# A change to a kernel

A Trainium2 kernel in raw Bass. Each change is traced through the code before it is run; then its result is given, and at the end why.

## The inputs

From the reference program:

~~~python
D_MODEL = 1024
BATCH = 1
SEQ = 1024
DEPTH = 1
DEC_BATCH = 8
DEC_SEQ = 4
PAST_LEN = 256
PAGE_SIZE = 128
SSM_WIDTH = D_MODEL // 2
SSM_GROUP_CH = 16
N_SSM_GROUPS = SSM_WIDTH // SSM_GROUP_CH
SSM_STATE = 64
HEAD_DIM = 64
HEADS_PER_GROUP = D_MODEL // 256
WINDOWS = (128, 512, 2048)
DILATIONS = (1, 4, 16)
N_ATTN_GROUPS = len(WINDOWS)
ATTN_QKV_WIDTH = N_ATTN_GROUPS * HEADS_PER_GROUP * HEAD_DIM
ATTN_OUT_WIDTH = HEADS_PER_GROUP * HEAD_DIM
IN_PROJ_WIDTH = SSM_WIDTH + 3 * ATTN_QKV_WIDTH
N_EXPERT_GROUPS = 4
EXPERTS_PER_GROUP = 8
N_EXPERTS = N_EXPERT_GROUPS * EXPERTS_PER_GROUP
TOP_K_IN_GROUP = 2
EXPERT_FF = D_MODEL // 4
RMS_EPS = 1e-6
NEG_INF = -1e30
kernel_name = "hybrid_s5_dilated_attn_hmoe_step"
~~~

The reference program's inputs, by name, type and shape:

~~~text
x_prompt: float32 [1, 1024, 1024]
x_sample: float32 [8, 4, 1024]
cache_k_w128: float32 [1, 8, 128, 4, 64]
cache_v_w128: float32 [1, 8, 128, 4, 64]
cache_k_w512: float32 [1, 8, 256, 4, 64]
cache_v_w512: float32 [1, 8, 256, 4, 64]
cache_k_w2048: float32 [1, 8, 256, 4, 64]
cache_v_w2048: float32 [1, 8, 256, 4, 64]
state_ssm_re: float32 [1, 8, 32, 64]
state_ssm_im: float32 [1, 8, 32, 64]
c_prompt: float32 [1, 1024]
c_sample: float32 [8, 1024]
w_ada: float32 [1, 1024, 6144]
b_ada: float32 [1, 6144]
g_norm_mix: float32 [1, 1024]
g_norm_ffn: float32 [1, 1024]
g_final: float32 [1024]
w_in: float32 [1, 1024, 2816]
ssm_a_re: float32 [1, 32, 64]
ssm_a_im: float32 [1, 32, 64]
ssm_b_re: float32 [1, 32, 64, 16]
ssm_b_im: float32 [1, 32, 64, 16]
ssm_c_re: float32 [1, 32, 16, 64]
ssm_c_im: float32 [1, 32, 16, 64]
ssm_log_step: float32 [1, 32]
ssm_d: float32 [1, 512]
w_glu: float32 [1, 512, 512]
w_br_ssm: float32 [1, 512, 1024]
w_br_attn: float32 [1, 256, 1024]
w_mgate: float32 [1, 1024, 2048]
b_mgate: float32 [1, 2048]
w_out: float32 [1, 1024, 1024]
w_router_grp: float32 [1, 1024, 4]
b_router_grp: float32 [1, 4]
w_router_exp: float32 [1, 1024, 32]
b_router_exp: float32 [1, 32]
w_exp_gate: float32 [1, 32, 1024, 256]
w_exp_up: float32 [1, 32, 1024, 256]
w_exp_down: float32 [1, 32, 256, 1024]
~~~

## The kernel

This version passes the check below. Parts that the changes do not touch are left out, as marked.

~~~python
import math
from contextlib import ExitStack
import numpy as np
import concourse.bass as bass
from concourse import mybir
ALU = mybir.AluOpType
ACT = mybir.ActivationFunctionType
AX = mybir.AxisListType
F32 = mybir.dt.float32
I32 = mybir.dt.int32
U32 = mybir.dt.uint32
P = 128
D = 1024
KT = D // P
SEQ = 1024
DEC_B, DEC_T = 8, 4
NS = DEC_B * DEC_T
N = SEQ + NS
TT = SEQ // P
NT = TT + 1
CH = 3
CW = N // CH
HEADS, HD = 4, 64
GROUPS = 3
DIL = (1, 4, 16)
WIN = (128, 512, 2048)
PAST = 256
SSM_W, SSM_G, SSM_C, SSM_S = 512, 32, 16, 64
SP2 = SSM_G // 2
L = 8
# ... lines 31 to 35 left out
ROUNDS = sum(CAP) // P
OVB = 25
# ... lines 38 to 50 left out
        self.sem, self.n = sem, 0
    def step(self, eng, ins):
        self.n += 1
        ins.then_inc(self.sem, 1)
        eng.wait_ge(self.sem, self.n)
def build(nc, I, O, scratch):
    ctx = ExitStack()
    with ctx:
        def sb(name, shape, dt=F32, stack=ctx):
            return stack.enter_context(nc.sbuf_tensor(name, shape, dt))
        front_sems = []
        def sem(name):
            if front_sems is not None:
                s = nc.alloc_semaphore(name)
                front_sems.append(s)
                return s
            return ctx.enter_context(nc.semaphore(name))
# ... lines 68 to 72 left out
        prm_t = sb("prm_t", [P, 80])
# ... lines 74 to 79 left out
        u_rows = sb("u_rows", [P, SSM_G, L, SSM_C])
# ... lines 81 to 84 left out
        ht3 = h_t[:, :].rearrange("p (k n) -> p k n", k=KT)
        psum = ctx.enter_context(nc.psum_tensor("psum", [P, 8, 512], F32))
        bank = [psum[:, i, :] for i in range(8)]
# ... lines 88 to 135 left out
        with ExitStack() as st:
# ... lines 137 to 159 left out
            with nc.Block() as block:
# ... lines 161 to 187 left out
                def _(pool):
# ... lines 189 to 195 left out
                    for n, (g, t) in enumerate(k_jobs):
                        pool.wait_ge(s_kt_ev, n + 1)
                        if t < TT:
                            lo = t - (TT - min(WIN[g], SEQ) // P)
# ... lines 200 to 337 left out
                def _(act):
# ... lines 339 to 352 left out
                    for e, u in enumerate(units):
                        if u[0] != "x" and units[e - 1][0] == "x":
# ... lines 355 to 357 left out
                            for k in range(1, KT, 2):
                                nc.scalar.activation(ht3[:, k, 0:SEQ], ht3[:, k, 0:SEQ], ACT.Identity,
                                                     bias=mod_t[:, k, 0:1], scale=gain1[:, k, 0:1]).then_inc(s_hma, 1)
# ... lines 361 to 517 left out
        OB = 4
# ... lines 519 to 525 left out
        with ExitStack() as st:
# ... lines 527 to 530 left out
            with nc.Block() as block:
# ... lines 532 to 561 left out
                def _(pe):
                    def scores(u):
# ... lines 564 to 566 left out
                        for h in range(HEADS):
                            par, k2 = h % 2, h // 2
                            lo = HD * par
# ... lines 570 to 580 left out
                    def turn_probs(u):
# ... lines 582 to 590 left out
                    def values(u):
                        g, t = att[u]
                        if u >= 2:
                            pe.wait_ge(s_o, u - 1)
                        for kb in range(nkb[u]):
                            wait_pt_copied(pe, kb_before[u] + kb)
                        prev = t - 1 if g == 0 else t - 4
                        for h in range(HEADS):
                            slot = 2 * (h % 2) + h // 2
                            for kb in range(nkb[u]):
                                tile = t if kb == nkb[u] - 1 else prev
                                m = nc.tensor.matmul(bank[6 + u % 2][:, h * HD:(h + 1) * HD], pt_sb[:, u % 2, kb, slot, :],
                                                     v_rows[:, g, tile, h * HD:(h + 1) * HD],
                                                     start=(kb == 0), stop=(kb == nkb[u] - 1))
                        m.then_inc(s_pv, 1)
# ... lines 606 to 641 left out
                def _(act):
                    A = nc.scalar
                    for i in range(NU + 2):
                        if i < NU:
# ... lines 646 to 649 left out
                            for s in range(HEADS):
                                h = 2 * (s % 2) + s // 2
                                m = A.activation(p_sb[:, i % 2, s, 0:w], s_sb[:, i % 2, s, 0:w], ACT.Exp,
                                                 bias=o_sb[:, i % OB, h, HD:HD + 1], scale=1.0,
# ... lines 654 to 691 left out
        ys = ring_f[0:DEC_B, 4096:6144].rearrange("p (i n r c) -> p i n r c", i=DEC_T, n=SP2, r=2)
        ca_re = big[:, 2112:4160].rearrange("p (n i c) -> p n i c", n=SP2, i=L)
        ca_im = big[:, 4160:6208].rearrange("p (n i c) -> p n i c", n=SP2, i=L)
        ba_re = ring_f[:, 4096:6144].rearrange("p (n i c) -> p n i c", n=SP2, i=L)
        ba_im = ring_f[:, 6144:8192].rearrange("p (n i c) -> p n i c", n=SP2, i=L)
# ... lines 697 to 699 left out
        PI1 = 6.28125
        PI2 = float(np.float32(np.round((TWO_PI - PI1) * 2 ** 20) / 2 ** 20))
# ... lines 702 to 711 stand in the diff
        s_kc, s_vc = [sem(f"cache_k{g}_loaded") for g in range(GROUPS)], [sem(f"cache_v{g}_loaded") for g in range(GROUPS)]
        s_ktp, s_kte = sem("cache_k_t_in_psum"), sem("cache_k_t_copied")
# ... lines 714 to 718 left out
        s_clr, s_all, s_dif, s_ex, s_mrg = (sem("merge_cleared"), sem("merge_rows_loaded"), sem("max_differences"),
                                            sem("max_factors"), sem("merged"))
        s_atp, s_ate = sem("attn_t_in_psum"), sem("attn_t_copied")
        s_dve3, s_pool3 = sem("dve_chain3"), sem("pool_chain3")
        s_pl, s_bl, s_cl, s_hl = sem("ssm_params_loaded"), sem("ssm_b_loaded"), sem("ssm_c_loaded"), sem("ssm_h0_loaded")
        s_dtr, s_pt4, s_ct4 = sem("step_rows_ready"), sem("params_in_psum"), sem("c_in_psum")
        s_a1, s_a2, s_a3, s_a4 = sem("dt_ready"), sem("exponents_ready"), sem("magnitudes_ready"), sem("angles_ready")
        s_a5 = sem("sines_ready")
        s_pw, s_cah, s_ca = sem("powers_ready"), sem("c_ready"), sem("ca_ready")
        s_qp = sem("query_pairs_ready")
        s_gu, s_gc, s_gst = sem("gate_unit_in_psum"), sem("gate_unit_ready"), [sem(f"gate_unit_stored{i}") for i in range(GB)]
        kt_banks = [(g, i) for g in range(GROUPS) for i in range(8 * 2 * DK[g] // 512)]
        kt_before = [sum(1 for b in kt_banks if b[0] < g) for g in range(GROUPS + 1)]
# ... lines 732 to 739 stand in the diff
        with ExitStack() as st:
            tmp_e = big[:, 0:1024].rearrange("p (n c) -> p n c", n=SP2)
            b_raw = big[:, 1024:1536].rearrange("p (i n c) -> p i n c", i=2, n=SP2)
            rp = big[:, 1536:1792].rearrange("p (i j n) -> p i j n", i=2, j=L)
# ... lines 744 to 747 left out
            g_sb = sb("gate_units", [P, GB, CW], stack=st)
# ... lines 749 to 761 left out
            MERGE = ((kct, 0, 5), (kc, 5, NT))
            merge = [x[:, 0:(t1 - t0) * 792].rearrange("p (t g h d) -> p t g h d", t=t1 - t0, g=GROUPS, h=HEADS) for x, t0, t1 in MERGE]
# ... lines 764 to 766 left out
            with nc.Block() as block:
                @block.sync
                def _(sp):
                    def load_cache(src, dst, s, g):
                        rows = src[0].rearrange("n s h d -> n s (h d)")
# ... lines 772 to 781 left out
                    for i, nm_ in enumerate(("ssm_b_re", "ssm_b_im")):
                        for r in range(2):
                            sp.dma_start(b_raw[64 * r:64 * r + 64, i, :, :],
                                         I[nm_][0].rearrange("(n r) s c -> r s n c", r=2)[r]).then_inc(s_bl, 16)
                    for i, nm_ in enumerate(("ssm_c_re", "ssm_c_im")):
                        for n in range(SP2):
                            sp.dma_start(c_rows4[16 * (n % 8):16 * (n % 8) + 16, 2 * i + n // 8, :].rearrange("c (r s) -> c r s", r=2),
                                         I[nm_][0, 2 * n:2 * n + 2].rearrange("r c s -> c r s")).then_inc(s_cl, 16)
                    for i, nm_ in enumerate(("state_ssm_re", "state_ssm_im")):
                        sp.dma_start(h_rows4[:, i, :], I[nm_][0].rearrange("b (n r) s -> (b n) (r s)", r=2)).then_inc(s_hl, 16)
                    for g in range(GROUPS):
# ... lines 793 to 798 left out
                        if g:
                            sp.wait_ge(s_or, g)
                            for h in range(HEADS):
                                sp.dma_start(scratch["att_rows"][SEQ:N, g - 1, h, :], d_sb[h * NS:(h + 1) * NS, :]).then_inc(s_ost, 16)
                    sp.wait_ge(s_or, GROUPS)
                    for h in range(HEADS):
                        sp.dma_start(scratch["att_rows"][SEQ:N, GROUPS - 1, h, :], d_sb[h * NS:(h + 1) * NS, :]).then_inc(s_ost, 16)
                    sp.wait_ge(s_clr, 1)
                    for m_, (_, t0, t1) in zip(merge, MERGE):
                        t1 = min(t1, TT)
                        sp.dma_start(m_[:, 0:t1 - t0].rearrange("p t g h d -> p t (g h d)"),
                                     scratch["att_rows"][t0 * P:t1 * P].rearrange("(t p) g h d -> p t (g h d)", p=P)).then_inc(s_all, 16)
                    sp.wait_ge(s_ost, 64 * GROUPS)
# ... lines 812 to 823 stand in the diff
                    pi = pw[:, 1, 1:L + 1, :].rearrange("p i n -> p n i").unsqueeze(3).to_broadcast(sh)
                    cr, nci = (cc[:, i, :, :].unsqueeze(2).to_broadcast(sh) for i in range(2))
                    tmp = e_im.rearrange("p n (i c) -> p n i c", i=L)
# ... lines 827 to 831 left out
                    G.tensor_tensor(ca_im, tmp, ca_im, ALU.subtract).then_inc(s_ca, 1)
                @block.tensor
                def _(pe):
                    T_ = nc.tensor
                    done = [0]
                    def fill(step):
                        for u in range(done[0], done[0] + FILL[step]):
# ... lines 839 to 842 left out
                            w_ = ring[:, b % 2, :].rearrange("p (k c) -> p k c", k=KT)
# ... lines 844 to 928 left out
                def _(dve):
                    V = nc.vector
                    c = Counted(s_dve3)
                    def tt(out, a, b, op):
                        c.step(dve, V.tensor_tensor(out, a, b, op))
                    def cmul(o_re, o_im, a_re_, a_im_, b_re_, b_im_, tmp):
                        tt(o_re, a_re_, b_re_, ALU.mult)
                        tt(tmp, a_im_, b_im_, ALU.mult)
                        tt(o_re, o_re, tmp, ALU.subtract)
                        tt(o_im, a_re_, b_im_, ALU.mult)
                        tt(tmp, a_im_, b_re_, ALU.mult)
                        tt(o_im, o_im, tmp, ALU.add)
# ... lines 941 to 947 left out
                    lr, li, dt = pc[:, 0:16], pc[:, 16:32], sm[:, 2, :]
                    tt(sm[:, 3, :], lr, dt, ALU.mult)
                    tt(sm[:, 4, :], li, dt, ALU.mult)
                    dve.sem_inc(s_a3, 1)
# ... lines 952 to 959 left out
                    c.step(dve, V.tensor_scalar(sm[:, 9, :], sm[:, 9, :], -1.0, math.pi / 2, ALU.mult, ALU.add))
                    dve.sem_inc(s_a3, 1)
                    dve.wait_ge(s_ct4, 1)
                    c.step(dve, V.tensor_copy(cc[:, 0, :, :], bank[0][:, 0:256].rearrange("p (n c) -> p n c", c=SSM_C)))
                    c.step(dve, V.tensor_scalar(cc[:, 1, :, :], bank[0][:, 256:512].rearrange("p (n c) -> p n c", c=SSM_C), -1.0, None, ALU.mult))
# ... lines 965 to 1013 stand in the diff
                    for g in range(GROUPS):
# ... lines 1015 to 1031 left out
                            dve.wait_ge(s_ost, 64 * g)
                        V.tensor_reduce(d_sb[:, HD:HD + 1], s2[:, 0:wd], AX.X, ALU.max, negate=True).then_inc(s_nx, 1)
# ... lines 1034 to 1044 stand in the diff
                        dst = (sm[:, k, :], sm[:, 14 + k, :])
                        tt(dst[0], src[0], src[0], ALU.mult)
                        tt(tp[:, 0:16], src[1], src[1], ALU.mult)
                        tt(dst[0], dst[0], tp[:, 0:16], ALU.subtract)
# ... lines 1049 to 1054 left out
                    while w < NCH:
                        sh = [P, SP2, w]
# ... lines 1057 to 1067 left out
                    lo, tm = tot[0], tot[1]
# ... lines 1069 to 1073 left out
                    dve.sem_inc(s_dif, 1)
# ... lines 1075 to 1088 left out
                    dve.sem_inc(s_mrg, 1)
# ... lines 1090 to 1094 left out
                def _(act):
                    A = nc.scalar
                    done = [0]
                    def finish(step):
                        for u in range(done[0], done[0] + FILL[step]):
# ... lines 1100 to 1111 stand in the diff
                    finish("start")
                    finish("params")
                    act.wait_ge(s_a1, 1)
                    A.activation(sm[:, 2, :], pc[:, 32:48], ACT.Exp).then_inc(s_a2, 1)
                    act.wait_ge(s_a3, 1)
                    A.activation(sm[:, 5, :], sm[:, 3, :], ACT.Exp).then_inc(s_a4, 1)
                    A.activation(sm[:, 6, :], sm[:, 3, :], ACT.Exp, scale=float(L)).then_inc(s_a4, 1)
                    act.wait_ge(s_a3, 2)
                    A.activation(sm[:, 8, :], sm[:, 4, :], ACT.Sin).then_inc(s_a5, 1)
                    A.activation(sm[:, 7, :], sm[:, 9, :], ACT.Sin).then_inc(s_a5, 1)
                    finish("c_h0")
                    for g in range(GROUPS):
# ... lines 1124 to 1132 left out
                        A.activation(o2[:, :], bank[2][0:HD, 0:P], ACT.Copy).then_inc(s_oa, 1)
# ... lines 1134 to 1137 left out
                    A.activation(small[1][:, :, :, :], small[0][:, :, :, :], ACT.Exp, scale=-1.0).then_inc(s_ex, 1)
# ... lines 1139 to 1143 left out
        s_ut, s_ue, s_ust = sem("u_t_in_psum"), sem("u_t_copied"), sem("u_sample_t_in_psum")
        s_wt, s_we, s_v, s_ve = sem("inject_t_in_psum"), sem("inject_copied"), sem("injected_in_psum"), sem("injected_copied")
        s_x, s_y, s_ye, s_ys, s_yse = (sem("states_ready"), sem("y_in_psum"), sem("y_activated"), sem("y_sample_in_psum"),
                                       sem("y_sample_activated"))
        s_yt, s_yte = sem("y_t_in_psum"), sem("y_t_copied")
# ... lines 1149 to 1176 stand in the diff
                    sp.wait_ge(s_fxe, 1)
                    for i, nm_ in enumerate(("p_re", "p_im")):
                        sp.dma_start(O[nm_][0, 0].rearrange("(n r) s -> n (r s)", r=2), f_out[0:SP2, i, :]).then_inc(s_fo, 16)
# ... lines 1180 to 1185 stand in the diff
                    G.memset(us.rearrange("p g j c -> p (g j c)"), 0.0).then_inc(s_usz, 1)
                    G.memset(toe.rearrange("p g c -> p (g c)"), 0.0).then_inc(s_tz, 1)
# ... lines 1188 to 1193 stand in the diff
                    act.wait_ge(s_ust, 1)
                    A.activation(u_t[:, :, NCH:NCH + 16], bank[2].rearrange("p (g c) -> p g c", c=16), ACT.Copy).then_inc(s_ue, 1)
                    for i in range(8):
# ... lines 1197 to 1202 stand in the diff
                        if n >= 2:
                            act.wait_ge(s_v, n - 1)
                        A.activation(w_sb[:, n % 2, :, :], bank[4 + n % 2][:, 0:2 * P].rearrange("p (i c) -> p i c", i=2), ACT.Copy).then_inc(s_we, 1)
                    copy_w(0)
                    for n in range(SP2):
                        if n + 1 < SP2:
                            copy_w(n + 1)
                        act.wait_ge(s_v, n + 1)
                        src = bank[6 + n % 2]
# ... lines 1212 to 1218 stand in the diff
                            m = A.activation(y_rows[:, :, 4 * q:4 * q + 4, r, :].rearrange("p i n c -> p n i c"),
# ... lines 1220 to 1229 stand in the diff
                            act.wait_ge(s_gle, i - 1)
                        A.activation(sig[:, (i % 2) * CW:(i % 2 + 1) * CW], bank[i % 2][:, 0:CW], ACT.Sigmoid).then_inc(s_gs, 1)
# ... lines 1232 to 1237 stand in the diff
                        for j in range(4):
                            m = T_.transpose(bank[i % 2][:, j * P:(j + 1) * P],
                                             u_rows[:, 4 * i + j, :, :].rearrange("p j c -> p (j c)"), ident[:, :])
                        m.then_inc(s_ut, 1)
                    pe.wait_ge(s_usl, 16 * 2 * DEC_T)
# ... lines 1243 to 1248 stand in the diff
                            pe.wait_ge(s_ge, i - 3)
                        for j in range(4):
                            n = 4 * (i // 2) + j
                            o = bank[4 + i % 4][0:SSM_C, j * P:(j + 1) * P]
                            for a, c0, c1 in ((0, cc[:, 0], ca_re), (1, cc[:, 1], ca_im)):
                                lhs = bb[lo:lo + 64, a, n, :]
                                T_.matmul(o[:, 0:SSM_C], lhs, c0[lo:lo + 64, n, :], start=(a == 0 and True), stop=(a == 1), skip_group_check=True)
# ... lines 1256 to 1263 stand in the diff
                        for i, b_ in enumerate((ba_re, ba_im)):
# ... lines 1265 to 1267 left out
                    for n in range(SP2):
                        if n + 1 < SP2:
                            turn(n + 1)
                        pe.wait_ge(s_we, n + 1)
                        if n >= 2:
                            pe.wait_ge(s_ve, n - 1)
                        for i in range(2):
                            for r in range(2):
# ... lines 1276 to 1281 stand in the diff
                        pe.wait_ge(s_ye, ct + 1)
# ... lines 1283 to 1289 left out
                    for q in range(4):
# ... lines 1291 to 1296 stand in the diff
                                                            (4, DEC_B, slice(0, DEC_B), slice(NCH + 1, NV), slice(136, 144))):
                            for j in range(4):
                                n = 4 * q + j
# ... lines 1300 to 1310 stand in the diff
                    pe.wait_ge(s_yse, 4)
                    for ct in range(4):
                        for i in range(DEC_T):
                            m = T_.transpose(bank[2][:, (ct * DEC_T + i) * 8:(ct * DEC_T + i) * 8 + 8],
                                             ys[:, i, 4 * ct:4 * ct + 4].rearrange("p n r c -> p (n r c)"), ident[0:8, 0:8])
# ... lines 1316 to 1334 left out
                def _(dve):
                    V = nc.vector
                    c = Counted(s_dve4)
                    def tt(out, a, b, op):
                        c.step(dve, V.tensor_tensor(out, a, b, op))
                    def cmul(o_re, o_im, a_re_, a_im_, b_re_, b_im_, tmp):
                        tt(o_re, a_re_, b_re_, ALU.mult)
                        tt(tmp, a_im_, b_im_, ALU.mult)
                        tt(o_re, o_re, tmp, ALU.subtract)
                        tt(o_im, a_re_, b_im_, ALU.mult)
                        tt(tmp, a_im_, b_re_, ALU.mult)
                        tt(o_im, o_im, tmp, ALU.add)
# ... lines 1347 to 1382 left out
                    sh = [P, SP2, DEC_B]
# ... lines 1384 to 1403 left out
                    for i in range(12):
                        ct, n = i // CH, i % CH
                        dve.wait_ge(s_gs, i + 1)
                        V.tensor_tensor(y2_t[:, ct, n * CW:(n + 1) * CW], y_t[:, ct, n * CW:(n + 1) * CW],
                                        sig[:, (i % 2) * CW:(i % 2 + 1) * CW], ALU.mult).then_inc(s_gle, 1)
# ... lines 1409 to 1421 left out
        GL = 3
        s_w5 = [sem(f"weights5_{i}_loaded") for i in range(RING)]
        s_br, s_xr5 = sem("branch_w_loaded"), sem("x_rows_again")
# ... lines 1425 to 1431 stand in the diff
            sg = sb("gate_units5", [P, GL, 2, CW], stack=st)
            ex = big[:, 10560:10560 + 4 * KT * NS].rearrange("p (v k n) -> p v k n", v=4, k=KT)
            w_o = I["w_out"][0]
            with nc.Block() as block:
                @block.sync
                def _(sp):
                    sp.dma_start(w_bs[:, :, :], I["w_br_ssm"][0].rearrange("(k p) c -> p k c", p=P)).then_inc(s_br, 16)
                    sp.dma_start(w_ba[:, :, :], I["w_br_attn"][0].rearrange("(k p) c -> p k c", p=P)).then_inc(s_br, 16)
                    for u in range(8 * CH):
                        if u >= GL:
                            sp.wait_ge(s_md, u - GL + 1)
                        for i in range(2):
                            sp.dma_start(sg[:, u % GL, i, :], scratch["gates"][8 * i + u // CH, :, u % CH * CW:(u % CH + 1) * CW]).then_inc(s_gl5[u % GL], 16)
# ... lines 1445 to 1447 left out
                        if 7 <= u < 7 + TT:
                            sp.dma_start(x2[:, u - 7, :], I["x_prompt"][0, (u - 7) * P:(u - 6) * P, :]).then_inc(s_xr5, 16)
# ... lines 1450 to 1478 left out
                def _(act):
                    A = nc.scalar
                    for v in range(4):
# ... lines 1482 to 1487 stand in the diff
                    c = Counted(s_dve5)
                    c.step(dve, V.tensor_scalar(gain1[:, :, :], mod_t[:, 32:40, :], 1.0, None, ALU.add))
                    c.step(dve, V.tensor_tensor(gain1[:, :, :], gain1[:, :, :], prm_t[:, 56:64].unsqueeze(2).to_broadcast([P, KT, 9]), ALU.mult))
                    for v, src in enumerate((mod_t[:, 16:24, :], gain1[:, :, :], mod_t[:, 24:32, :], mod_t[:, 40:48, :])):
                        m = V.tensor_copy(ex[:, v].rearrange("p k (b t) -> p k b t", t=DEC_T),
# ... lines 1493 to 1497 left out
                    for u in range(8 * CH):
                        m_, j = u // CH, u % CH
# ... lines 1500 to 1506 stand in the diff
        slot_i = sb("slot_i", [P, 2, NT], I32)
# ... lines 1508 to 1521 left out
        PAIRS = 6
# ... lines 1523 to 1543 left out
        at = [0]
# ... lines 1545 to 1560 left out
        both, earlier = take(NT, NE), take(NT, NE)
# ... lines 1562 to 1590 left out
        s_ht5, s_hc5, s_lg, s_lgc = (sem("h2_t_in_psum"), sem("h2_t_copied"), sem("logits_in_psum"), sem("logits_ready"))
# ... lines 1592 to 1633 left out
        with nc.Block() as block:
# ... lines 1635 to 1901 left out
            def _(act):
                A = nc.scalar
# ... lines 1904 to 1989 left out
            def _(dve):
                V = nc.vector
                c = Counted(s_dve6)
                def tt(out, a, b, op):
                    c.step(dve, V.tensor_tensor(out, a, b, op))
# ... lines 1995 to 2009 left out
                def tile(i):
                    t = TILES[i]
                    r = rows_of(t)
                    rows_ = row_p if t < TT else row_s
# ... lines 2014 to 2272 left out
def kernel(**inputs):
# ... lines 2274 to 2277 left out
    arrays, ins, outs, scratch = {}, {}, {}, {}
    for name, value in inputs.items():
        a = _np.ascontiguousarray(value)
        arrays["in_" + name] = a
        ins[name] = nc.dram_tensor("in_" + name, a.shape, mybir.dt.from_np(a.dtype), kind="ExternalInput").ap()
    for name, shape in _OUT:
        outs[name] = nc.dram_tensor("out_" + name, shape, F32, kind="ExternalOutput").ap()
    for name, shape in _SCRATCH:
        scratch[name] = nc.dram_tensor("tmp_" + name, shape, F32).ap()
# ... lines 2287 to 2289 left out
~~~

## The check

Each version is built for the chip and then run in the instruction-level simulator with its race detector on. The run must end, and the outputs must be finite and agree with the reference within bounds. A version can fail by a data race, a semaphore race, a deadlock, NaN or inf, wrong values, a read of memory that it has not written, or a refusal by the build. The simulator fills memory that was never written with NaN and refuses most reads of bytes that still belong to an earlier tile.

## Change 1, to the kernel above

~~~diff
--- before.py
+++ after.py
@@ -702,10 +702,13 @@
         PI3 = TWO_PI - PI1 - PI2
         ROUND = 1.5 * 2 ** 23
         GB = 3
-        FILL = {"start": 2, "params": 2, "c_h0": 9, "merge": 6, "merged": 8}
+        FILL = {"start": 2, "params": 1, "c_h0": 3, "merge": 5, "merged": 4}
         for g in range(GROUPS):
-            FILL.update({f"scores{g}": 1, f"turn_scores{g}": 1, f"turn_probs{g}": 2, f"values{g}": 1, f"rows{g}": 1, f"next{g}": 1})
+            FILL.update({f"scores{g}": 1, f"turn_scores{g}": 1, f"turn_probs{g}": 1, f"values{g}": 1, f"rows{g}": 1, f"next{g}": 0})
         GATE_UNITS = 2 * KT * CH
+        EARLY_UNITS = sum(FILL.values())
+        LATE_TRIPLES = list(range(EARLY_UNITS // 3, GATE_UNITS // 3))
+        assert EARLY_UNITS == 30 and len(LATE_TRIPLES) == 6
         DK = (128, 256, 64)
         KB = (1, 2, 1)
         KP = (128, 128, 64)
@@ -732,8 +735,8 @@
         st34 = ExitStack()
         pc = sb("ssm_pc", [P, 48], stack=st34)
         sm = sb("ssm_small", [P, 16, SP2], stack=st34)
-        bb = sb("b_bar", [P, 2, SP2, SSM_C], stack=st34)
-        cc = sb("c_cols", [P, 2, SP2, SSM_C], stack=st34)
+        bb_cc = sb("b_bar_c", [P, 4 * SP2 * SSM_C], stack=st34)
+        bb, cc = (bb_cc[:, 512 * i:512 * (i + 1)].rearrange("p (a n c) -> p a n c", a=2, n=SP2) for i in range(2))
         pw = sb("powers", [P, 2, L + 1, SP2], stack=st34)
         tp = sb("tmp_pow", [P, 256], stack=st34)
         h0 = sb("h0_cols", [P, 2, SP2, DEC_B], stack=st34)
@@ -812,12 +815,12 @@
                     sp.dma_start(merge[1][0:NS, TT - 5].rearrange("p g h d -> p (g h d)"),
                                  scratch["att_rows"][SEQ:N].rearrange("n g h d -> n (g h d)")).then_inc(s_all, 16)
                     for i in range(GB):
-                        sp.wait_ge(s_gst[i], 16 * (GATE_UNITS // GB))
+                        sp.wait_ge(s_gst[i], 16 * (EARLY_UNITS // GB))
                 @block.gpsimd
                 def _(pool):
                     G = nc.gpsimd
                     c = Counted(s_pool3)
-                    pool.wait_ge(s_qp, 1)
+                    pool.wait_ge(s_pw, 1)
                     pool.wait_ge(s_cah, 1)
                     sh = [P, SP2, L, SSM_C]
                     pr = pw[:, 0, 1:L + 1, :].rearrange("p i n -> p n i").unsqueeze(3).to_broadcast(sh)
@@ -965,49 +968,58 @@
                     c.step(dve, V.tensor_copy(h0[:, 0], bank[1][:, 0:P].rearrange("p (b n) -> p n b", n=SP2)))
                     c.step(dve, V.tensor_copy(h0[:, 1], bank[1][:, P:2 * P].rearrange("p (b n) -> p n b", n=SP2)))
                     dve.sem_inc(s_cah, 1)
-                    dve.wait_ge(s_a5, 2)
-                    dve.wait_ge(s_a4, 2)
                     co, si, mag = sm[:, 7, :], sm[:, 8, :], sm[:, 5, :]
-                    c.step(dve, V.memset(pw[:, 0, 0, :], 1.0))
-                    c.step(dve, V.memset(pw[:, 1, 0, :], 0.0))
-                    tt(pw[:, 0, 1, :], mag, co, ALU.mult)
-                    tt(pw[:, 1, 1, :], mag, si, ALU.mult)
-                    def power(k, lo, hi, n):
-                        sh = [P, n, SP2]
-                        t_ = tp[:, 0:n * SP2].rearrange("p (k n) -> p k n", k=n)
-                        cmul(pw[:, 0, lo:hi, :], pw[:, 1, lo:hi, :], pw[:, 0, 1:1 + n, :], pw[:, 1, 1:1 + n, :],
-                             pw[:, 0, k, :].unsqueeze(1).to_broadcast(sh), pw[:, 1, k, :].unsqueeze(1).to_broadcast(sh), t_)
-                    power(1, 2, 3, 1)
-                    power(2, 3, 5, 2)
-                    power(4, 5, 9, 4)
-                    dve.sem_inc(s_pw, 1)
-                    for j in range(L):
-                        c.step(dve, V.tensor_copy(rp[:, :, j, :], pw[:, :, L - 1 - j, :]))
-                    a_re_, a_im_ = pw[:, 0, 1, :], pw[:, 1, 1, :]
-                    er, fr, fi, den, tm = sm[:, 10, :], sm[:, 11, :], sm[:, 12, :], sm[:, 13, :], sm[:, 14, :]
-                    c.step(dve, V.tensor_scalar(er, a_re_, -1.0, None, ALU.add))
-                    tt(den, lr, lr, ALU.mult)
-                    tt(tm, li, li, ALU.mult)
-                    tt(den, den, tm, ALU.add)
-                    c.step(dve, V.reciprocal(den, den))
-                    tt(fr, er, lr, ALU.mult)
-                    tt(tm, a_im_, li, ALU.mult)
-                    tt(fr, fr, tm, ALU.add)
-                    tt(fr, fr, den, ALU.mult)
-                    tt(fi, a_im_, lr, ALU.mult)
-                    tt(tm, er, li, ALU.mult)
-                    tt(fi, fi, tm, ALU.subtract)
-                    tt(fi, fi, den, ALU.mult)
-                    dve.wait_ge(s_bl, 64)
-                    sh = [P, SP2, SSM_C]
-                    t_ = tp[:, 0:256].rearrange("p (n c) -> p n c", c=SSM_C)
-                    cmul(bb[:, 0], bb[:, 1], fr.unsqueeze(2).to_broadcast(sh), fi.unsqueeze(2).to_broadcast(sh),
-                         b_raw[:, 0], b_raw[:, 1], t_)
-                    sh = [P, SP2, L, SSM_C]
+                    def powers():
+                        dve.wait_ge(s_a5, 2)
+                        dve.wait_ge(s_a4, 2)
+                        c.step(dve, V.memset(pw[:, 0, 0, :], 1.0))
+                        c.step(dve, V.memset(pw[:, 1, 0, :], 0.0))
+                        tt(pw[:, 0, 1, :], mag, co, ALU.mult)
+                        tt(pw[:, 1, 1, :], mag, si, ALU.mult)
+                        def power(k, lo, hi, n):
+                            sh = [P, n, SP2]
+                            t_ = tp[:, 0:n * SP2].rearrange("p (k n) -> p k n", k=n)
+                            cmul(pw[:, 0, lo:hi, :], pw[:, 1, lo:hi, :], pw[:, 0, 1:1 + n, :], pw[:, 1, 1:1 + n, :],
+                                 pw[:, 0, k, :].unsqueeze(1).to_broadcast(sh), pw[:, 1, k, :].unsqueeze(1).to_broadcast(sh), t_)
+                        power(1, 2, 3, 1)
+                        power(2, 3, 5, 2)
+                        power(4, 5, 9, 4)
+                        dve.sem_inc(s_pw, 1)
+                    def b_bar():
+                        for j in range(L):
+                            c.step(dve, V.tensor_copy(rp[:, :, j, :], pw[:, :, L - 1 - j, :]))
+                        a_re_, a_im_ = pw[:, 0, 1, :], pw[:, 1, 1, :]
+                        er, fr, fi, den, tm = sm[:, 10, :], sm[:, 11, :], sm[:, 12, :], sm[:, 13, :], sm[:, 14, :]
+                        c.step(dve, V.tensor_scalar(er, a_re_, -1.0, None, ALU.add))
+                        tt(den, lr, lr, ALU.mult)
+                        tt(tm, li, li, ALU.mult)
+                        tt(den, den, tm, ALU.add)
+                        c.step(dve, V.reciprocal(den, den))
+                        tt(fr, er, lr, ALU.mult)
+                        tt(tm, a_im_, li, ALU.mult)
+                        tt(fr, fr, tm, ALU.add)
+                        tt(fr, fr, den, ALU.mult)
+                        tt(fi, a_im_, lr, ALU.mult)
+                        tt(tm, er, li, ALU.mult)
+                        tt(fi, fi, tm, ALU.subtract)
+                        tt(fi, fi, den, ALU.mult)
+                        dve.wait_ge(s_bl, 64)
+                        sh = [P, SP2, SSM_C]
+                        t_ = tp[:, 0:256].rearrange("p (n c) -> p n c", c=SSM_C)
+                        cmul(bb[:, 0], bb[:, 1], fr.unsqueeze(2).to_broadcast(sh), fi.unsqueeze(2).to_broadcast(sh),
+                             b_raw[:, 0], b_raw[:, 1], t_)
+                    sh4 = [P, SP2, L, SSM_C]
                     tmp4 = e_re.rearrange("p n (i c) -> p n i c", i=L)
-                    cmul(ba_re, ba_im, rp[:, 0].rearrange("p i n -> p n i").unsqueeze(3).to_broadcast(sh),
-                         rp[:, 1].rearrange("p i n -> p n i").unsqueeze(3).to_broadcast(sh),
-                         bb[:, 0].unsqueeze(2).to_broadcast(sh), bb[:, 1].unsqueeze(2).to_broadcast(sh), tmp4)
+                    rp_re, rp_im = (rp[:, i].rearrange("p i n -> p n i").unsqueeze(3).to_broadcast(sh4) for i in range(2))
+                    bb_re, bb_im = (bb[:, i].unsqueeze(2).to_broadcast(sh4) for i in range(2))
+                    def b_table_re():
+                        tt(ba_re, rp_re, bb_re, ALU.mult)
+                        tt(tmp4, rp_im, bb_im, ALU.mult)
+                        tt(ba_re, ba_re, tmp4, ALU.subtract)
+                    def b_table_im():
+                        tt(ba_im, rp_re, bb_im, ALU.mult)
+                        tt(tmp4, rp_im, bb_re, ALU.mult)
+                        tt(ba_im, ba_im, tmp4, ALU.add)
                     c.step(dve, V.memset(q_pair[:, :, :, :], 0.0))
                     V.tensor_copy(q_pair[0:HD, :, 0, :], q_new[0:HD, :, :])
                     V.tensor_copy(q_pair[HD:P, :, 1, :], q_new[HD:P, :, :]).then_inc(s_qp, 1)
@@ -1034,11 +1046,13 @@
                         dve.wait_ge(s_ptp, g + 1)
                         V.tensor_copy(pt2[0:w, 0:KB[g], :], bank[1][0:w, 0:KB[g] * P].rearrange("p (b c) -> p b c", c=P))
                         V.tensor_copy(pt2[0:NS, 2, :], bank[1][0:NS, 256:384]).then_inc(s_pte, 1)
+                        (powers, b_bar, b_table_re)[g]()
                         dve.wait_ge(s_oa, g + 1)
                         V.tensor_tensor(o2[:, :], o2[:, :], bank[3][0:HD, 0:P], ALU.add).then_inc(s_os, 1)
                         dve.wait_ge(s_orp, g + 1)
                         V.tensor_copy(d_sb[:, 0:HD], bank[3][:, 256:256 + HD]).then_inc(s_or, 1)
                     V.memset(merge[1][:, TT - 5].rearrange("p g h d -> p (g h d)"), 1.0).then_inc(s_clr, 1)
+                    b_table_im()
                     k = 0
                     src = (co, si)
                     for _ in range(3):
@@ -1100,12 +1114,12 @@
                             act.wait_ge(s_gu, u + 1)
                             if u >= GB:
                                 act.wait_ge(s_gst[u % GB], 16 * (u // GB))
-                            A.activation(g_sb[:, u % GB, :], bank[4 + u % 4][:, 0:CW], ACT.Sigmoid,
+                            A.activation(g_sb[:, u % GB, :], bank[4 + u % 4][:, 0:CW], ACT.Identity,
                                          bias=prm_t[:, 64 + u // 3:65 + u // 3]).then_inc(s_gc, 1)
                             act.wait_ge(s_gc, u + 1)
                             act.dma_start(scratch["gates"][u // 3, :, u % 3 * CW:(u % 3 + 1) * CW], g_sb[:, u % GB, :]).then_inc(s_gst[u % GB], 16)
                             b = u // 6 + 2
-                            if u % 6 == 5 and b < 8:
+                            if u % 6 == 5 and b < EARLY_UNITS // 6:
                                 act.dma_start(ring[:, b % 2, :].rearrange("p (k c) -> p k c", k=KT),
                                               I["w_mgate"][0][:, b * WB:(b + 1) * WB].rearrange("(k p) c -> p k c", p=P)).then_inc(s_gw[b % 2], 16)
                         done[0] += FILL[step]
@@ -1149,28 +1163,50 @@
         s_fin, s_fx, s_fxe, s_fo = sem("final_states_ready"), sem("final_states_in_psum"), sem("final_states_copied"), sem("states_stored")
         s_wg, s_gl, s_gs, s_gle = sem("w_glu_loaded"), sem("glu_in_psum"), sem("glu_sigmoid"), sem("glu_done")
         s_dve4 = sem("dve_chain4")
+        LATE = 3 * len(LATE_TRIPLES)
+        TAPS_FILL, INJECT_FILL = (1, 1, 1, 1, 1, 1, 1, 0), (0, 0, 1, 0, 0, 1, 0, 0, 1, 0, 0, 1, 0, 0, 1, 0)
+        SCAN_FILL, Y_FILL = 3, (1, 1, 1, 0)
+        assert sum(TAPS_FILL) + sum(INJECT_FILL) == 12 and SCAN_FILL + sum(Y_FILL) == LATE - 12
+        LATE_BANK = [2 + i % 2 for i in range(12)] + [5, 2, 3] + [5] * 3
+        s_lw = [sem(f"late_gate_w{i}_loaded") for i in range(len(LATE_TRIPLES))]
+        s_lgt, s_lgc, s_lgst = (sem("late_gate_in_psum"), sem("late_gate_ready"), [sem(f"late_gate_stored{i}") for i in range(2)])
         with ExitStack() as st:
             u_t = sb("u_t", [P, SSM_G, NCH + 2 * DEC_B], stack=st)
             w_sb = sb("w_sb", [P, 2, 2, P], stack=st)
             vs = sb("v_sample", [P, 2, SP2, DEC_B], stack=st)
             fs = sb("f_sample", [P, 2, DEC_B, SP2], stack=st)
             f_out = sb("f_out", [P, 4, P], stack=st)
+            w_late = sb("late_gate_w", [P, KT * P], stack=st)
+            g_late = sb("late_gates", [P, 2, CW], stack=st)
+            u_all = u_rows[:, :, :, :].rearrange("p g j c -> p (g j c)")
+            late_w = [x.rearrange("p (k c) -> p k c", k=KT) for x in
+                      (w_late[:, :], u_all[:, 0:1024], u_all[:, 1024:2048], u_all[:, 2048:3072], bb_cc[:, :], w_late[:, :])]
             d_row = w_sb[0:SSM_C].rearrange("p a i c -> p (a i c)")
             d_eye = f_out[0:SSM_C].rearrange("p i c -> p (i c)").rearrange("p (g c) -> p g c", g=SSM_G)
             sig = t_im.rearrange("p n c -> p (n c)")
             with nc.Block() as block:
                 @block.sync
                 def _(sp):
+                    def load_late(i):
+                        x = LATE_TRIPLES[i]
+                        sp.dma_start(late_w[i], I["w_mgate"][0][:, x * P:(x + 1) * P].rearrange("(k p) c -> p k c", p=P)).then_inc(s_lw[i], 16)
                     sp.dma_start(d_row, I["ssm_d"].to_broadcast([SSM_C, SSM_W])).then_inc(s_dl, 16)
+                    load_late(0)
                     sp.wait_ge(s_usz, 1)
                     for t in range(DEC_T):
                         src = scratch["u_new"].rearrange("(b t) (g c) -> t b g c", t=DEC_T, c=SSM_C)[t]
                         sp.dma_start(us[0:8, :, DEC_T + t, :], src).then_inc(s_usl, 16)
                         sp.dma_start(us[8:16, :, t, :], src).then_inc(s_usl, 16)
+                    sp.wait_ge(s_ut, 8)
+                    for i in range(1, 4):
+                        load_late(i)
                     sp.wait_ge(s_gd, 1)
                     sp.wait_ge(s_tz, 1)
                     for j in range(L):
                         sp.dma_start(toe[SSM_C * j:SSM_C * (j + 1), :, SSM_C * j:P], g_all[:, :, 0:P - SSM_C * j]).then_inc(s_toe, 16)
+                    load_late(4)
+                    sp.wait_ge(s_lgt, 3)
+                    load_late(5)
                     sp.wait_ge(s_v, SP2)
                     sp.dma_start(ring[:, 3, :].rearrange("p (k c) -> p k c", k=4),
                                  I["w_glu"][0].rearrange("(k p) c -> p k c", p=P)).then_inc(s_wg, 16)
@@ -1180,6 +1216,8 @@
                     for i, nm_ in enumerate(("s_re", "s_im")):
                         sp.dma_start(O[nm_][0].rearrange("b (n r) s -> (b n) (r s)", r=2), f_out[:, 2 + i, :]).then_inc(s_fo, 16)
                     sp.wait_ge(s_fo, 64)
+                    for i in range(2):
+                        sp.wait_ge(s_lgst[i], 16 * (LATE // 2))
                 @block.gpsimd
                 def _(pool):
                     G = nc.gpsimd
@@ -1188,6 +1226,17 @@
                 @block.scalar
                 def _(act):
                     A = nc.scalar
+                    late_done = [0]
+                    def late(n):
+                        for i in range(late_done[0], late_done[0] + n):
+                            x, j = LATE_TRIPLES[i // 3], i % 3
+                            act.wait_ge(s_lgt, i + 1)
+                            if i >= 2:
+                                act.wait_ge(s_lgst[i % 2], 16 * (i // 2))
+                            A.activation(g_late[:, i % 2, :], bank[LATE_BANK[i]][:, 0:CW], ACT.Identity, bias=prm_t[:, 64 + x:65 + x]).then_inc(s_lgc, 1)
+                            act.wait_ge(s_lgc, i + 1)
+                            act.dma_start(scratch["gates"][x, :, j * CW:(j + 1) * CW], g_late[:, i % 2, :]).then_inc(s_lgst[i % 2], 16)
+                        late_done[0] += n
                     for i in range(8):
                         act.wait_ge(s_ut, i + 1)
                         A.activation(u_t[:, 4 * i:4 * i + 4, 0:NCH], bank[i % 2].rearrange("p (g c) -> p g c", g=4), ACT.Copy).then_inc(s_ue, 1)
@@ -1197,6 +1246,7 @@
                         act.wait_ge(s_g, i + 1)
                         A.activation(g_all.rearrange("p (n r) c -> p r n c", r=2)[:, i % 2, 4 * (i // 2):4 * (i // 2) + 4, :],
                                      bank[4 + i % 4][0:SSM_C].rearrange("p (n c) -> p n c", n=4), ACT.Copy).then_inc(s_ge, 1)
+                        late(TAPS_FILL[i])
                     act.wait_ge(s_deye, 1)
                     def copy_w(n):
                         act.wait_ge(s_wt, n + 1)
@@ -1212,7 +1262,9 @@
                         src = src[:, 0:272].rearrange("p (i c) -> p i c", i=2)
                         A.activation(v_both[:, :, n, 1:1 + NCH], src[:, :, 0:NCH], ACT.Copy)
                         A.activation(vs[:, :, n, :], src[:, :, NCH:136], ACT.Copy).then_inc(s_ve, 1)
+                        late(INJECT_FILL[n])
                     act.wait_ge(s_ue, 9)
+                    late(SCAN_FILL)
                     for q in range(4):
                         act.wait_ge(s_y, q + 1)
                         for r in range(2):
@@ -1220,10 +1272,9 @@
                                              bank[2 * (q % 2) + r].rearrange("p (n i c) -> p n i c", n=4, i=L), ACT.Gelu_apprx_tanh)
                         m.then_inc(s_ye, 1)
                         act.wait_ge(s_ys, q + 1)
-                        for r in range(2):
-                            m = A.activation(ys[:, :, 4 * q:4 * q + 4, r, :].rearrange("p i n c -> p n i c"),
-                                             bank[4 + r][0:DEC_B].rearrange("p (n i c) -> p n i c", n=4, i=L)[:, :, 0:DEC_T], ACT.Gelu_apprx_tanh)
-                        m.then_inc(s_yse, 1)
+                        A.activation(ys[:, :, 4 * q:4 * q + 4, :, :].rearrange("p i n r c -> p (n r) i c"),
+                                     bank[4][0:DEC_B].rearrange("p (x i c) -> p x i c", x=8, i=DEC_T), ACT.Gelu_apprx_tanh).then_inc(s_yse, 1)
+                        late(Y_FILL[q])
                     for i in range(12):
                         act.wait_ge(s_gl, i + 1)
                         if i >= 2:
@@ -1232,6 +1283,19 @@
                 @block.tensor
                 def _(pe):
                     T_ = nc.tensor
+                    late_done = [0]
+                    def late(n):
+                        for i in range(late_done[0], late_done[0] + n):
+                            w_, j = late_w[i // 3], i % 3
+                            pe.wait_ge(s_lw[i // 3], 16)
+                            same = [x for x in range(i) if LATE_BANK[x] == LATE_BANK[i]]
+                            if same:
+                                pe.wait_ge(s_lgc, same[-1] + 1)
+                            for k in range(KT):
+                                m = T_.matmul(bank[LATE_BANK[i]][:, 0:CW], w_[:, k, :], ht3[:, k, j * CW:(j + 1) * CW],
+                                              start=(k == 0), stop=(k == KT - 1))
+                            m.then_inc(s_lgt, 1)
+                        late_done[0] += n
                     for i in range(8):
                         if i >= 2:
                             pe.wait_ge(s_ue, i - 1)
@@ -1243,6 +1307,7 @@
                     for g in range(SSM_G):
                         m = T_.transpose(bank[2][:, 16 * g:16 * g + 16], us[:, g, :, :].rearrange("p j c -> p (j c)"), ident[0:16, 0:16])
                     m.then_inc(s_ust, 1)
+                    pe.wait_ge(s_ue, 9)
                     for i in range(8):
                         r, lo = i % 2, 64 * (i % 2)
                         if i >= 4:
@@ -1256,8 +1321,8 @@
                                 m = T_.matmul(o[:, SSM_C:P], lhs, c1[lo:lo + 64, n, 0:L - 1, :].rearrange("p i c -> p (i c)"),
                                               start=False, stop=(a == 1), skip_group_check=True)
                         m.then_inc(s_g, 1)
+                        late(TAPS_FILL[i])
                     pe.wait_ge(s_ge, 8)
-                    pe.wait_ge(s_ue, 9)
                     def turn(n):
                         if n >= 2:
                             pe.wait_ge(s_we, n - 1)
@@ -1276,6 +1341,9 @@
                                 m = T_.matmul(bank[6 + n % 2][64 * r:64 * r + 64, 136 * i:136 * i + 136],
                                               w_sb[:, n % 2, i, 64 * r:64 * r + 64], u_t[:, 2 * n + r, 0:136], start=True, stop=True)
                         m.then_inc(s_v, 1)
+                        late(INJECT_FILL[n])
+                    pe.wait_ge(s_we, SP2)
+                    late(SCAN_FILL)
                     pe.wait_ge(s_toe, 16 * L)
                     pe.wait_ge(s_ve, SP2)
                     def turn_y(ct):
@@ -1291,6 +1359,8 @@
                         pe.wait_ge(s_x, q + 1)
                         if q >= 2:
                             pe.wait_ge(s_ye, q - 1)
+                        if q == 1:
+                            pe.wait_ge(s_lgc, 12 + SCAN_FILL)
                         if q:
                             pe.wait_ge(s_yse, q)
                         for smp, width, rows_, cols, uc in ((0, NCH, slice(0, P), slice(0, NCH), slice(0, NCH)),
@@ -1300,11 +1370,15 @@
                                 for r in range(2):
                                     lo = 64 * r
                                     i_n = L if smp == 0 else DEC_T
-                                    o = bank[smp + (2 * (q % 2) if smp == 0 else 0) + r][rows_, j * P:j * P + i_n * SSM_C]
+                                    if smp == 0:
+                                        o = bank[2 * (q % 2) + r][rows_, j * P:(j + 1) * P]
+                                    else:
+                                        o = bank[4][rows_, j * P + r * DEC_T * SSM_C:j * P + (r + 1) * DEC_T * SSM_C]
                                     T_.matmul(o, v_re[lo:lo + 64, n, cols], ca_re[lo:lo + 64, n, 0:i_n].rearrange("p i c -> p (i c)"), start=True, stop=False)
                                     T_.matmul(o, v_im[lo:lo + 64, n, cols], ca_im[lo:lo + 64, n, 0:i_n].rearrange("p i c -> p (i c)"), start=False, stop=False)
                                     m = T_.matmul(o, u_t[:, 2 * n + r, uc], toe[:, 2 * n + r, 0:i_n * SSM_C], start=False, stop=True)
                             m.then_inc(s_y if smp == 0 else s_ys, 1)
+                        late(Y_FILL[q])
                         if q:
                             turn_y(q - 1)
                     turn_y(3)
@@ -1425,7 +1499,7 @@
         s_gl5 = [sem(f"gates{i}_loaded") for i in range(GL)]
         s_exp, s_vt, s_vc, s_vd = sem("vectors_expanded"), sem("vectors_in_psum"), sem("vectors_copied_act"), sem("vectors_copied_dve")
         s_mu, s_md = sem("merge_unit_in_psum"), sem("merge_unit_done")
-        s_dve5 = sem("dve_chain5")
+        s_dve5, s_sg5 = sem("dve_chain5"), sem("gates_activated")
         with ExitStack() as st:
             w_bs = sb("w_br_ssm", [P, 4, D], stack=st)
             w_ba = sb("w_br_attn", [P, 2, D], stack=st)
@@ -1482,6 +1556,9 @@
                         act.wait_ge(s_vt, v + 1)
                         b0 = 4 * (v % 2)
                         A.activation(row_p[VEC[v]].rearrange("p (b c) -> p b c", b=2), psum[:, b0:b0 + 2, :], ACT.Copy).then_inc(s_vc, 1)
+                    for u in range(8 * CH):
+                        act.wait_ge(s_gl5[u % GL], 32 * (u // GL + 1))
+                        A.activation(sg[:, u % GL, :, :], sg[:, u % GL, :, :], ACT.Sigmoid).then_inc(s_sg5, 1)
                 @block.vector
                 def _(dve):
                     V = nc.vector
@@ -1500,7 +1577,7 @@
                         tok = slice(j * CW, (j + 1) * CW)
                         b0 = 4 * (u % 2)
                         dve.wait_ge(s_mu, u + 1)
-                        dve.wait_ge(s_gl5[u % GL], 32 * (u // GL + 1))
+                        dve.wait_ge(s_sg5, u + 1)
                         V.tensor_tensor(sg[:, u % GL, 0, :], sg[:, u % GL, 0, :], bank[b0 + 2][:, 0:CW], ALU.mult)
                         c.step(dve, V.tensor_tensor(sg[:, u % GL, 1, :], sg[:, u % GL, 1, :], bank[b0 + 3][:, 0:CW], ALU.mult))
                         V.tensor_tensor(merged_t[:, m_, tok], sg[:, u % GL, 0, :], sg[:, u % GL, 1, :], ALU.add).then_inc(s_md, 1)
~~~

### Trace

1. The diff in order.
 - FILL shrinks. EARLY_UNITS and LATE_TRIPLES are new.
 - `bb` and `cc` become views of `bb_cc`.
 - The `s_gst` end count changes. Pool waits on `s_pw` instead of `s_qp`.
 - DVE splits the SSM work into `powers`, `b_bar`, `b_table_re` and `b_table_im`, placed inside and after the attention groups.
 - ACT stores unactivated gates and limits ring loads.
 - Block 4 gains `w_late`, `g_late`, `late_w`, six `s_lw`, `s_lgt`, `s_lgc`, two `s_lgst`, and PE/ACT `late` on banks 2, 3, 5.
 - PE moves `wait_ge(s_ue, 9)` forward. Sample outputs move from banks 4 and 5 to bank 4 alone, with one activation into `ys`.
 - Block 5 applies Sigmoid on ACT with `s_sg5`.

2. FILL counts. The fixed steps give 2+1+3+5+4 = 15. Each group gives 1+1+1+1+1+0 = 5, so three give 15, and the sum is 30. GATE_UNITS is 48, so LATE_TRIPLES is 10..15, length 6. Units 0..29 cover triples 0..9. Each `s_gst` receives 10 stores, and the end wait is 16*10. Agreed.

3. Are the ring blocks complete? Units use blocks u//6 = 0..4. Loads at u=5, 11, 17 bring b=2, 3, 4; u=23 gives b=5, refused by `b < 5`. ACT has waited `s_gu` u+1 before loading, so the old slot's last reader is finished. Blocks 0 and 1 come from omitted initial loads. The zero `next` count adds nothing on either side.

4. `bb_cc` has 4*16*16 = 1024 floats; the two views take 0:512 and 512:1024, each 2*16*16. Later it holds KT*P = 1024 floats. Sizes fit exactly.

5. Can Pool now read `pw` or `cc` too early? `powers` ends with `dve.sem_inc(s_pw, 1)` after counted waits on every write; `cc` is covered by `s_cah`. Its temporary is `e_im`, while DVE's is `e_re`. The old wait on `s_qp` gave no other printed data to Pool.

6. DVE order: group 0 runs `powers`, group 1 `b_bar`, group 2 `b_table_re`, then `b_table_im`. Each reads what an earlier one wrote: `rp` from `pw`, `bb` from `b_raw` after `s_bl` 64, `tmp4` fully consumed by a counted subtract before reuse. `s_a4` and `s_a5` are raised by ACT before `finish("c_h0")`, ahead of the group loop, so no cycle forms. The later squaring writes `sm` slots only after `b_bar` has used 10..14. `ba_re` and `ba_im` occupy ring columns 4096:8192; with slots of 2048 the gate weights occupy 0:4096. Whether `e_re` overlaps an attention buffer is decided in omitted lines.

7. Late schedule. TAPS_FILL gives units 0..6, INJECT_FILL gives 7..11 at n=2, 5, 8, 11, 14, SCAN gives 12..14, Y gives 15..17. ACT calls use the same tuples. Weight columns x*128 and bias 64+x reach column 79 of 80. A matmul is 128 by 128 with 352 moving columns, inside one bank.

8. Who fills `late_w` before each read? Slot 0 is loaded at start. Slots 1..3 overwrite `u_rows[0:3072]` after `s_ut` 8, when all eight transpose groups have finished reading. Slot 4 overwrites `bb_cc` after `s_gd`, following the tap copies; whether `s_gd` covers all eight is in omitted DVE lines, but it already releases the `g_all` DMAs. Slot 5 overwrites `w_late` after `s_lgt` 3, so units 0..2 are complete. PE waits `s_lw[i//3]` 16 each time.

9. Does SP's queue deadlock with PE? Taps need slots 0..2, all issued before SP waits `s_gd`. Injection needs slots 2 and 3, also before. Unit 12 needs slot 4, issued once taps are done. Unit 15 needs slot 5, which waits only for units 0..2. None waits on itself.

10. Banks 2 and 3. Bank 2 held the sample transposes; PE now waits `s_ue` 9 before taps, which covers ACT's copy. Unit 0 uses 2, unit 1 uses 3, unit 2 waits `s_lgc` 1, unit 7 waits 6, unit 11 waits 10. Unit 13 waits 11 and unit 14 waits 12. Before y group q=1 uses banks 2 and 3, PE waits `s_lgc` 15, exactly through unit 14.

11. Bank 5. Unit 12 has no earlier late user, but `pe.wait_ge(s_we, SP2)` covers ACT's reads of banks 4 and 5. Unit 15 waits `s_lgc` 13, unit 16 waits 16, unit 17 waits 17. The sample output no longer uses bank 5. The final `s_yse` 4 follows ACT's unit 17 read.

12. Can PE and ACT wait in a circle? In taps, ACT copies tap i, then finishes late unit i; PE issues `s_g` before that unit. For n=8, unit 9 needs `s_lgc` 8, from ACT at n=2. In y, ACT reaches late 15 after both `s_y` 1 and `s_ys` 1, which PE raised before issuing it. All progress.

13. Sample bank 4. Offset is j*128+r*64, so 4*2*64 = 512 columns; activation x=2j+r, i=4, c=16 agrees, and `(n r)` on `ys` has uniform step 16. Each start clears bits only after the previous three-matmul group is complete. Do row tiles r=0 and r=1 now collide in one bank? The Trainium skill's PSUM page warns of different row tiles of one tiling mode writing one bank × quadrant. Here every change from rows 0:64 to 64:128 has the 128-row `u_t` matmul between. That matmul needs both row halves, so the half tiles are not neighbours. This leaves some risk in how a checker treats the mixture.

14. `g_late` reuse: unit 2 waits its parity's 16, unit 17 waits 128, and SP ends at 16*9 = 144. Scratch stores therefore land before block 5. ACT waits `s_lgc` before each DMA.

15. Block 5: ACT waits 32*(u//3+1), applies Sigmoid in place, and raises `s_sg5` u+1; DVE then multiplies. Reload of the slot waits `s_md` u-2. ACT's vector loop precedes its gates, and PE's order is omitted; DVE's vector preparation also stands before its merge loop. Early and late values alike receive exactly one Sigmoid.

16. Does `h_t` stay intact in block 4, where late matmuls read `ht3` through unit 17? No printed line writes it; its possible aliases such as `y_t` are omitted. New storage is 4096+2816 bytes, and the total cannot be formed. Eleven semaphores are added, whose full count is omitted.

17. Forecast: the printed lines support a pass. The riskiest new access is the 18 late gates sharing banks, closed by `pe.wait_ge(s_lgc, 12 + SCAN_FILL)` and `pe.wait_ge(s_we, SP2)`. Remaining doubt lies in the mixed row tiles of bank 4 and in unseen aliases.

Verdict before the run: it passes the check (chance of passing: 75 in 100).

### Result

The version failed with a data race.

~~~text
PsumBankConflict: PSUM bank conflict (core 0): PE WRITE(psum) and the earlier PE WRITE(psum) both use PSUM bank 4, partitions 0-31, and nothing orders them: the earlier instruction is PE instruction #2367 and engine PE is only synchronized with PE instructions through #2317. PSUM collision: two Tensor Engine matmuls from different row tiles (stationary operands at SBUF partitions 0 and 64, tiling mode 64x32) write the same PSUM bank quadrant (partitions 0-7 and 0-7) without ordering. The PE array runs different row tiles of one tiling mode concurrently; on trn2 this is NRT error 1004 (PSUM_COLLISION) at 4 or more fp32 columns per matmul and silently wrong sums at 1-2 columns.
Prior Instruction I-5226 :  PE Matmult out=[dt.float32@psum_set+2048:[[4096, 8], [1, 64]]] in=[dt.float32@big_set+4160:[[19584, 64], [1, 64]], dt.float32@big_set+8657:[[19584, 64], [1, 8]]] start_tensor_calc=False stop_tensor_calc=False tile_size=(64, 32) tile_position=(0, 0) 
Current Instruction I-5228 :  PE Matmult out=[dt.float32@psum_set+2112:[[4096, 8], [1, 64]]] in=[dt.float32@big_set+1255488:[[19584, 64], [1, 64]], dt.float32@big_set+1259841:[[19584, 64], [1, 8]]] start_tensor_calc=True stop_tensor_calc=False tile_size=(64, 32) tile_position=(64, 0) 
~~~

## Trying a fix

Step 13 saw this risk but wrongly took the `u_t` matmul between the halves as ordering. I-5226 is the `v_im` by `ca_im` matmul for r=0 (row tile 0, `stop=False`), with columns 0:64 of bank 4; I-5228 is the `v_re` by `ca_re` matmul for r=1 (row tile 64), with columns 64:128. The change set this off by packing both r into bank 4; the old index gave them banks 4 and 5. PE is synchronized only through #2317, so a completion wait is needed between the halves. Grouping the sample work by r needs just one wait per q. Restoring bank 5 would collide with late units 15 to 17 there. `s_ys` can carry the middle count, so ACT must wait for 2 per q. Prompt outputs and taps still keep each row tile in its own bank.

~~~diff
--- before.py
+++ after.py
@@ -1272,5 +1272,5 @@
                                              bank[2 * (q % 2) + r].rearrange("p (n i c) -> p n i c", n=4, i=L), ACT.Gelu_apprx_tanh)
                         m.then_inc(s_ye, 1)
-                        act.wait_ge(s_ys, q + 1)
+                        act.wait_ge(s_ys, 2 * q + 2)
                         A.activation(ys[:, :, 4 * q:4 * q + 4, :, :].rearrange("p i n r c -> p (n r) i c"),
                                      bank[4][0:DEC_B].rearrange("p (x i c) -> p x i c", x=8, i=DEC_T), ACT.Gelu_apprx_tanh).then_inc(s_yse, 1)
@@ -1366,7 +1366,8 @@
                         for smp, width, rows_, cols, uc in ((0, NCH, slice(0, P), slice(0, NCH), slice(0, NCH)),
                                                             (4, DEC_B, slice(0, DEC_B), slice(NCH + 1, NV), slice(136, 144))):
-                            for j in range(4):
-                                n = 4 * q + j
-                                for r in range(2):
+                            for outer in range(2 if smp else 4):
+                                for inner in range(4 if smp else 2):
+                                    r, j = (outer, inner) if smp else (inner, outer)
+                                    n = 4 * q + j
                                     lo = 64 * r
                                     i_n = L if smp == 0 else DEC_T
@@ -1378,4 +1379,7 @@
                                     T_.matmul(o, v_im[lo:lo + 64, n, cols], ca_im[lo:lo + 64, n, 0:i_n].rearrange("p i c -> p (i c)"), start=False, stop=False)
                                     m = T_.matmul(o, u_t[:, 2 * n + r, uc], toe[:, 2 * n + r, 0:i_n * SSM_C], start=False, stop=True)
+                                if smp and outer == 0:
+                                    m.then_inc(s_ys, 1)
+                                    pe.wait_ge(s_ys, 2 * q + 1)
                             m.then_inc(s_y if smp == 0 else s_ys, 1)
                         late(Y_FILL[q])
~~~

The wait for `s_ys` 2q+1 completes every r=0 sample matmul before row tile 64 writes bank 4. Across q, `s_yse` orders the return to row tile 0. ACT reads at 2q+2, so no increment runs ahead of its wait. Column offsets and prompt order stay the same, and no semaphore or storage is added. An unseen waiter on `s_ys`, or a later fault hidden by this one in the late gates or block 5, remains the risk. Chance of passing: 77 in 100.

The patched version passed the check.

The run confirms that a wait on `s_ys` between the two halves removes the reported conflict and that the new counts cause no deadlock; the patched version was not run on a chip. The patch cures the fault and keeps one bank and one activation. It gives up the interleaving of the halves within each q. Bank 5 could serve again for r=1 if waits also ordered late units 12 and 15 to 17 against the sample work.

## Why change 1 failed

The deciding rule stands on the Trainium skill's PSUM page: different row tiles of one tiling mode must not write one bank × quadrant unordered, and disjoint columns do not exempt them. Before the change the `+ r` in the bank index kept the sample halves apart.

Chip harm is unclear. The full-height `u_t` matmul is issued between the pair, and whether it separates them on a chip is not settled here. The TensorE page reports matmuls starting and completing in program order, while the checker asks for explicit ordering.

The trace in hindsight. Step 13 reached the right place and dismissed it. It argued that the intervening matmul makes the half tiles "not neighbours", but adjacency is not part of the rule it cited, which asks for synchronisation between row tiles. Its remark that the previous three-matmul group is complete at each start agrees with the documented program order of matmuls, but that is no ordering that the checker accepts between row tiles.

The printed code was enough. `lo = 64 * r` fixes the row tile, `rows_` stays `slice(0, DEC_B)`, the new `o` fixes bank 4 for both `r`, and the only waits lie outside the `j` and `r` loops.

Step 17 listed mixed row tiles as a doubt yet ranked the late gates as the riskiest access. The recounted late-bank waits on bank 5 (13, 16, 17), the wait for 15 before y group q=1, and the total of eleven new semaphores hold.

To carry over. When a change packs outputs of matmuls from different row tiles of one tiling mode (here stationary operands that start at partitions 0 and 64) into one PSUM bank, check that their output partitions lie in different quadrants or that a wait orders them; disjoint columns, or a full-height matmul issued between them, did not satisfy the checker.
